# A change to a kernel

A Trainium2 kernel in raw Bass. Each change is traced through the code before it is run; then its result is given, and at the end why.

## The inputs

From the reference program:

~~~python
D_MODEL = 1024
BATCH = 1
SEQ = 512
DEPTH = 1
MIX_WIDTH = D_MODEL
MOBA_WIDTH = MIX_WIDTH // 2
MOBA_HEAD_DIM = 64
MOBA_HEADS = MOBA_WIDTH // MOBA_HEAD_DIM
MOBA_BLOCK = 256
MOBA_TOPK = 3
QUERY_CHUNK = 128
GDN_WIDTH = MIX_WIDTH - MOBA_WIDTH
GDN_HEAD_DIM = 128
GDN_HEADS = GDN_WIDTH // GDN_HEAD_DIM
GDN_CONV = 4
GDN_CHUNK = 64
IN_SPLITS = (MOBA_WIDTH,) * 4 + (GDN_WIDTH,) * 4 + (GDN_HEADS, GDN_HEADS)
IN_WIDTH = sum(IN_SPLITS)
RMS_EPS = 1e-6
NEG_INF = -1e30
A_HEADS = 4
A_DK = 128
A_DV = 128
A_CHUNK = 64
A_QK_W = A_HEADS * A_DK
A_V_W = A_HEADS * A_DV
B_HEADS = 8
B_KV_GROUPS = 2
B_HPG = B_HEADS // B_KV_GROUPS
B_HEAD_DIM = 64
B_Q_W = B_HEADS * B_HEAD_DIM
B_KV_W = B_KV_GROUPS * B_HEAD_DIM
CMP_LEN = 32
CMP_STRIDE = 16
CMP_HIDDEN = 256
SEL_LEN = 64
SEL_TOPK = 16
WINDOW = 512
Q_BLOCK = 128
FORCE_SCORE = 1e4
NEG = -1e30
ROPE_THETA = 500000.0
ROT_DIM = B_HEAD_DIM // 4
D_FF = 4 * D_MODEL
EPS = 1e-6
N_IN = int(sum(IN_SIZES))
def setup_inputs(seed=0):
    out = dict(first_inputs(seed))
    for name, value in second_inputs(seed + 1).items():
        if name != "x":
            out[name + "_2"] = value
    return out
def setup_inputs(seed=0):
    import zlib
    import numpy as np
    out = dict(_drawn_inputs(seed))
    spreads = {}
    factors = {'norm1_g_2': 5.4,
     'lb_param_2': 2.814,
     'hgrn_norm_g_2': 8.0,
     'cmp_pe_k_2': 8.0,
     'cmp_pe_v_2': 38.128,
     'cmp_w1_k_2': 2.87,
     'cmp_w2_k_2': 2.875,
     'norm2_g_2': 14.184,
     'final_g_2': 7.791}
    for name, (base, spread) in spreads.items():
        noise = np.random.default_rng([zlib.crc32(name.encode()), seed]).standard_normal(out[name].shape)
        drawn = base * np.exp(spread * noise) if base else spread * noise
        out[name] = __import__('jax').numpy.asarray(drawn.astype(out[name].dtype))
    for name, factor in factors.items():
        out[name] = (out[name] * factor).astype(out[name].dtype)
    return out
~~~

## The kernel

This version passes the check below. Parts that the changes do not touch are left out, as marked.

~~~python
from contextlib import ExitStack
import numpy as np
import concourse.bass as bass
from concourse import mybir
F32 = mybir.dt.float32
F32R = mybir.dt.float32r
I32 = mybir.dt.int32
ALU = mybir.AluOpType
ACT = mybir.ActivationFunctionType
AX = mybir.AxisListType.X
P = 128
T = 512
NT = T // P
D = 1024
KD = D // P
# ... lines 16 to 18 left out
H1, DH = 8, 64
HG, DG = 4, 128
N_CMP, CMP_C = 31, 32
# ... lines 22 to 64 left out
    at, out = 0, {}
# ... lines 66 to 82 left out
    row, col = np.arange(P)[:, None], np.arange(P)[None, :]
# ... lines 84 to 116 left out
def two_blocks(nc, units, consts, params, x, w_ba, norm_post, final_g, positions, pe_kv, w1_kv, w2_kv, out):
# ... lines 118 to 120 left out
    def sb(name, shape, dtype, at):
        return nc.alloc_sbuf_tensor_at(name, shape, dtype, offset=base + int(at * KB))
    with ctx:
# ... lines 124 to 128 left out
        SMALL = sb("small", [P, 384], F32, 14.5)
# ... lines 130 to 141 left out
        ident = const("ident")
# ... lines 143 to 162 left out
        for of_half, at in ((g_first, 0), (g_second, 1)):
# ... lines 164 to 175 left out
        aux = [nc.alloc_psum_tensor(f"aux{b}", [P, NC], F32) for b in range(4)]
# ... lines 177 to 190 left out
        flip_lo = sem("flip_lo")
# ... lines 192 to 210 left out
        def split_product(pe, bank, first_operand, second_operand, start, stop):
            (ah, al), (bh, bl) = first_operand, second_operand
            nc.tensor.matmul(bank, ah, bh, start=start, stop=False)
            nc.tensor.matmul(bank, ah, bl, start=False, stop=False)
            return nc.tensor.matmul(bank, al, bh, start=False, stop=stop)
        def weight_piece(pe, unit, j, b, k0, hi, lo, slab, first, last, tokens_out, halves=(0, 1)):
# ... lines 217 to 221 left out
            for kk in halves:
                k = k0 + kk
                cols = slice(b * P, (b + 1) * P)
# ... lines 225 to 246 left out
            def fill(n):
                end = min(at[0] + int(2 * n), 8 * units)
                while at[0] < end:
                    p, half = divmod(at[0], 2)
                    j, b = divmod(p, 4)
                    halves = (0, 1) if half == 0 and at[0] + 2 <= end else (half,)
                    weight_piece(pe, unit + j, j, b, 2 * j, hi, lo, slab, j == 0, j == units - 1, tokens_out, halves)
                    at[0] += len(halves)
# ... lines 255 to 260 left out
        def flip_chunk(pe, source, k, n):
            if n >= 4:
                pe.wait_ge(flip_lo, n - 3)
                pe.wait_ge(flip_hi, n - 3)
            for t in range(NT):
                done = nc.tensor.transpose(aux[k % 4][:, t * P:(t + 1) * P], source(t, k), ident)
            done.then_inc(flipped, 1)
        def flip_on_tensor(pe, source, chunks, count):
            for k in range(chunks):
                flip_chunk(pe, source, k, count + k)
        def residual_chunk(t, k):
            return X[:, t, k * P:(k + 1) * P]
        def weight_unit(pe, unit, j, hi, lo, slab, tokens_out, count):
            pe.wait_ge(flip_lo, count + 2 * j + 2)
            for b in range(4):
                weight_piece(pe, unit + j, j, b, 2 * j, hi, lo, slab, j == 0, j == UPS - 1, tokens_out)
        def opening_slab(pe, unit, slab, tokens_out, count, chunk_ready, rows):
# ... lines 278 to 280 left out
            pe.wait_ge(flip_lo, count + 2)
# ... lines 282 to 288 left out
            pe.wait_ge(flip_lo, count + KD)
            pe.wait_ge(consts_in, 16)
            pe.wait_ge(diag_ready, rows + 1)
            nc.tensor.matmul(aux[0][:], const("ones"), diag[:], start=True, stop=True).then_inc(row_summed, 1)
            weight_unit(pe, unit, 3, ht_hi, ht_lo, slab, tokens_out, count)
        def flip_hi_part(act, hi, chunks, count, weight, first=0):
            for k in range(first, chunks):
                act.wait_ge(flipped, count + k + 1)
                nc.scalar.activation(hi[:, k], aux[k % 4][:], ACT.Copy, scale=weight(k)).then_inc(flip_hi, 1)
        def flip_lo_chunk(eng, hi, lo, k, count, weight):
            eng.wait_ge(flip_hi, count + k + 1)
            nc.vector.scalar_tensor_tensor(out=lo[:, k], in0=aux[k % 4][:], scalar=weight(k),
                                           in1=hi[:, k].bitcast(F32), op0=ALU.mult,
                                           op1=ALU.subtract).then_inc(flip_lo, 1)
# ... lines 303 to 307 left out
        FLIP_A, FLIP_B = FLIP2 + KD, FLIP2 + KD + 4
# ... lines 309 to 318 left out
        def rstd_diagonal(step):
            for t in range(NT):
                done = nc.vector.tensor_scalar(diag[:, t * P:(t + 1) * P], ident, rstd[:, t:t + 1], None, ALU.mult)
# ... lines 322 to 324 left out
        def rstd_row(eng, rows):
            eng.wait_ge(row_summed, rows + 1)
            nc.vector.tensor_copy(R[:], aux[0][:]).then_inc(row_ready, 1)
            eng.wait_ge(row_ready, rows + 1)
        def small(a, n):
            return SMALL[:, a:a + n]
        ff_scale = small(348, 4)
        ss, rstd, tmp4 = small(0, 4), small(4, 4), small(8, 4)
        beta, gcol, ba, rkq, ssq = small(16, 16), small(32, 16), small(48, 32), small(80, 32), small(112, 32)
        eg, egl, dl, c_bk = small(144, 16), small(160, 16), small(176, 16), small(192, 16)
        c_kbg, c_kdec, c_rq = small(208, 16), small(224, 16), small(240, 16)
        half_ss, eps_col, deviation = small(340, 8), small(365, 1), small(366, 4)
        go_ss, go_rs, t32, nega = small(272, 16), small(288, 16), small(304, 32), small(336, 4)
        nmin, psum_, rs8 = small(0, 16), small(48, 16), small(80, 16)
# ... lines 339 to 353 left out
        def attention_on_tensor(pe, first, steps, B, score, values, fill):
            def scores(n):
# ... lines 356 to 363 left out
                score(n, B.scores[n % B.ring][:, :w], slice(t * P, (t + 1) * P), w).then_inc(scored, 1)
            def flip(n):
# ... lines 366 to 368 left out
                for j in range(n % NT + 1):
                    done = nc.tensor.transpose(B.flips[n % len(B.flips)][:, j * P:(j + 1) * P],
                                               B.pr[:, n % B.ring, j * P:(j + 1) * P], ident)
                done.then_inc(probs_flipped, 1)
            def weigh(n):
# ... lines 374 to 377 left out
                for j in range(t + 1):
                    done = nc.tensor.matmul(B.values[n % len(B.values)][:, :DH],
# ... lines 380 to 391 left out
        def attention_on_scalar(act, first, steps, B, beside):
            def move(n):
                w = (n % NT + 1) * P
                act.wait_ge(probs_flipped, first + n + 1)
                nc.scalar.activation(B.pt[:, n % 2, :w], B.flips[n % len(B.flips)][:, :w],
                                     ACT.Copy).then_inc(probs_out, 1)
            for n in range(steps + B.lag):
                if n < steps:
# ... lines 400 to 403 left out
                    nc.scalar.activation(B.pr[:, n % B.ring, :w], B.pr[:, n % B.ring, :w], ACT.Exp,
                                         scale=-1.0, bias=nmin[:, m:m + 1],
# ... lines 406 to 409 left out
        def attention_on_vector(eng, first, steps, B, step, stage, parts, opened, bias, gate, result, beside):
# ... lines 411 to 416 left out
            def negate(n):
# ... lines 418 to 422 left out
                nc.vector.tensor_tensor_reduce(
                    out=B.pr[:, n % B.ring, :w], in0=B.scores[n % B.ring][:, :w], in1=bias(n)[:, T - w:],
                    scale=1.0, scalar=3.0e38, op0=ALU.add, op1=ALU.min,
                    accum_out=nmin[:, m:m + 1]).then_inc(biased, 1)
            def finish(n):
# ... lines 428 to 435 left out
                nc.vector.scalar_tensor_tensor(out=result(n), in0=B.values[n % len(B.values)][:, :DH],
# ... lines 437 to 456 left out
        on = {n: sem(n) for n in names}
        def as_heads(bank):
            return bank[:].rearrange("p (h t) -> p h t", h=HG)
        def as_blocks(bank, rows=slice(0, P)):
            return bank[rows, 0:HG * DH].rearrange("p (h t) -> p h t", h=HG)
# ... lines 462 to 470 left out
        PB2 = sb("feature_major_2", [P, 16, T], F32, 96)
        PA2 = sb("token_major_2", [P, 3, NT, NC], F32, 128)
        VH, AG, VSW = PA2[:, 0], PA2[:, 1], PA2[:, 2]
# ... lines 474 to 481 left out
        pos = sb("positions_sb", [P, T], I32, 202)
        ks2 = sb("k_split_2", [P, 2, 2, T], F32R, 160)
        kt2 = sb("k_turned_2", [P, 2, 2, T], F32R, 136)
        kc2 = sb("cmp_tokens", [P, 2, 2, T], F32, 198)
        xc = sb("cmp_blocks", [P, 2, 2, 8, 2, CMP_C], F32, 176)
        w1 = sb("cmp_w1", [P, 2, 8, 256], F32, 96)
# ... lines 488 to 493 stand in the diff
        vcz = sb("cmp_values", [P, 2, 4, DH], F32, 134)
        lc = sb("cmp_logits", [P, NT, 8, CMP_C], F32, 184)
        pc = sb("cmp_probs", [P, NT, 8, CMP_C], F32, 188)
        pct = sb("cmp_probs_t", [P, NT, 2, P], F32, 192)
        q_st2 = [sb("q_split_even", [P, 2, T], F32R, 168), sb("q_split_odd", [P, 2, T], F32R, 128)]
        pr2 = sb("probs_2", [P, 2, T], F32, 172)
        pt2 = sb("probs_t_2", [P, 2, T], F32, 176)
        branch_banks = Banks([aux[0], aux[1]], [aux[2]], [aux[3]], pr2, pt2)
        gate_a = sb("gate_tanh_a", [P, 8, T], F32, 96)
# ... lines 503 to 511 left out
        last_y = [small(352 + t, 1) for t in range(NT)]
        c1, c2, h_ss, h_rs = small(16, 4), small(20, 4), small(32, 16), small(48, 16)
        neg_c1, decs = small(28, 4), (small(24, 4), small(12, 4))
        mn16, sm16 = small(64, 16), small(80, 16)
        names2 = ("x2_squares lb_in lb_tanh lb_done h_am gate_th h_th h_lf h_b h_exps h_tail h_et "
                 "h_kl h_ktflip h_ktm h_attn h_kv h_states h_o h_oa h_summed rot_ready rot_used roped "
                 "cmp_moved cmp_blocks hid_out hid4_ready cmp_kv cmp_z c_scores c_shift c_exp c_probs "
                 "c_flip k_split_2 c_flip_out c_values c_out sine m_merged mt_hi_s mt_lo_s x3_squares "
                 "square_s ffhi_s fflo_s x4_squares final_s final_n last_scale trig_in gate_tanh v_scaled g_silu ya_ready hid_zero ").split()
        for n in names2:
            on[n] = sem(n)
        pos_in, fin_in, pe_in, w2_in = sem("pos_in"), sem("fin_in"), sem("pe_in"), sem("w2_in")
        keys_turned = sem("keys_turned")
        w1_in = [sem(f"w1_in{j}") for j in range(2)]
        w1_used = sem("w1_used")
        CHUNKS = HG_CHUNK
        def chunked(buf):
# ... lines 529 to 535 stand in the diff
            nc.tensor.matmul(bank[:], const("rope_swap"), PB2[:, ch], start=True, stop=True)\
                .then_inc(on["rot_ready"], 1)
        def hgrn_head_on_tensor(pe, h, fill):
            KD, KT, QL, KL = (HB[f"{n}{h % 2}"] for n in ("KD", "KT", "QL", "KL"))
            fill(4)
            if h == 3:
                pe.wait_ge(on["rot_used"], 4)
# ... lines 543 to 545 left out
            for t in range(NT):
                done = nc.tensor.transpose(aux[0][:, t * P:(t + 1) * P], KL[:, t * P:(t + 1) * P], ident)
# ... lines 548 to 550 left out
            for t in range(NT):
                a, m, z = t * P, t * P + CHUNKS, (t + 1) * P
                qd = PB2[:, h]
# ... lines 554 to 581 left out
        def pe_second(pe):
            pe.wait_ge(flip_hi, FLIP2 - 2)
            pe.wait_ge(flip_lo, FLIP2 - 2)
            for t in range(NT):
                pe.wait_ge(on["post_done"], t + 1)
                for k in range(2):
                    done = nc.tensor.transpose(aux[k][:, t * P:(t + 1) * P], residual_chunk(t, k), ident)
# ... lines 589 to 591 left out
            pe.wait_ge(flip_lo, FLIP2 + 2)
# ... lines 593 to 600 left out
            pe.wait_ge(flip_lo, FLIP2 + 4)
# ... lines 602 to 605 left out
            pe.wait_ge(flip_lo, FLIP2 + 6)
            fill(4)
            pe.wait_ge(flip_lo, FLIP2 + 8)
# ... lines 609 to 612 left out
            weight_slab(pe, U_B2 + UPS, ht_hi, ht_lo, SLAB_B2 + 1, False)
            weight_slab(pe, U_AI, ht_hi, ht_lo, SLAB_AI, True)
            for b in range(4):
                pe.wait_ge(acc_out[b], SLAB_Q2)
            for h in range(HG):
                hgrn_head_on_tensor(pe, h, slab_in_pieces(pe, h * UPS + U_Q2, ht_hi, ht_lo, h + SLAB_Q2, h >= 2))
            fill = slab_in_pieces(pe, U_GATE, ht_hi, ht_lo, SLAB_GATE, False)
# ... lines 620 to 671 stand in the diff
                                                   pc[:, 2 * a + t, 4 * g:4 * g + 4], ident)
                done.then_inc(on["c_flip"], 1)
            for t in range(NT):
                pe.wait_ge(on["c_flip_out"], t // 2 + 1)
                if t >= 2:
                    pe.wait_ge(on["c_out"], t - 1)
                for g in range(2):
                    done = nc.tensor.matmul(aux[t % 2][:, g * 256:(g + 1) * 256], pct[:, t, g], vcz[:, g],
# ... lines 680 to 683 left out
            def branch_fill(n):
                for p in range(pieces_by(n - 1), pieces_by(n)):
                    if p < 48:
                        gates[p // 16](1)
                    else:
                        halves[(p - 48) // 8](1)
            def branch_values(n, j):
                a = n // STEPS * P + n // NT % 2 * DH
                return VSW[:, j, a:a + DH]
            def branch_score(n, bank, tokens, w):
                branch, group = n // STEPS, n // NT % 2
                q = q_st2[n // 8 % 2][:, group, tokens]
                nc.tensor.matmul(bank, q, ks2[:, branch, group, :w], start=True, stop=False)
                return nc.tensor.matmul(bank, q, kt2[:, branch, group, :w], start=False, stop=True)
# ... lines 698 to 700 left out
            flip_on_tensor(pe, lambda t, k: YB[:, t, k * P:(k + 1) * P], 4, FLIP_B)
            with pe.Fori(0, 2) as s:
                weight_slab(pe, s * 2 + (U_BR + 4), yb_hi, yb_lo, s + (SLAB_BR + 2), False, units=2,
                            operand=(flip_lo, FLIP_B))
# ... lines 705 to 738 left out
        def hgrn_exps_on_scalar(act, h):
# ... lines 740 to 745 left out
            nc.scalar.activation(HB[f"KD{h % 2}"][:], HB["B"][:], ACT.Exp, scale=-1.0).then_inc(on["h_exps"], 1)
# ... lines 747 to 749 left out
        def hgrn_head_on_scalar(act, h):
            act.wait_ge(on["h_ktflip"], h + 1)
            nc.scalar.activation(HB["KTM"][:], aux[0][:], ACT.Copy).then_inc(on["h_ktm"], 1)
            act.wait_ge(on["h_o"], h + 1)
            nc.scalar.activation(OA[:, :, h], aux[3][:].rearrange("p (t d) -> p t d", t=NT),
                                 ACT.Copy).then_inc(on["h_oa"], 1)
# ... lines 756 to 758 left out
        def act_second(act):
# ... lines 760 to 771 left out
            nc.scalar.activation(deviation, ss, ACT.Sqrt, scale=1.0 / D,
                                 bias=eps_col).then_inc(on["x2_squares"], 1)
            act.wait_ge(on["lb_in"], 1)
            nc.scalar.activation(c1, c1, ACT.Tanh, scale=0.5).then_inc(on["lb_tanh"], 1)
            for b in range(4):
                act.wait_ge(acc_out[b], SLAB_AI)
            nc.scalar.activation(PB2[:, 4:8], PB2[:, 4:8], ACT.Tanh, scale=0.5).then_inc(on["h_th"], 1)
            act.wait_ge(on["h_th"], 1)
            act.wait_ge(on["lb_done"], 1)
            for h in range(HG):
                nc.scalar.activation(LF[:, h], PB2[:, 4 + h], ACT.Ln, scale=c1[:, h:h + 1],
# ... lines 783 to 785 left out
            for b in range(4):
                wait_bank(act, b, SLAB_AI, U_AI + UPS - 1)
                nc.scalar.activation(VH[:, b], acc[b][:], ACT.Copy, scale=rstd[:, b:b + 1]).then_inc(acc_out[b], 1)
            act.wait_ge(on["trig_in"], 1)
            nc.scalar.activation(rope[:], rope[:], ACT.Sin).then_inc(on["sine"], 1)
            def move_tokens(kv, ch):
                for g in range(2):
                    src = PB2[g * DH:(g + 1) * DH, ch]
                    act.dma_start(kc2[0:DH, kv, g], src).then_inc(on["cmp_moved"], 16)
                    act.dma_start(kc2[DH:P, kv, g, 0:T - 1], src[:, 1:T]).then_inc(on["cmp_moved"], 16)
            for h in range(HG):
# ... lines 797 to 799 left out
                for b in range(4):
                    wait_bank(act, b, h + SLAB_Q2, h * UPS + (U_Q2 + UPS - 1))
                    if h >= 2:
                        nc.scalar.activation(PA2[:, h - 1, b], acc[b][:], ACT.Copy,
                                             scale=rstd[:, b:b + 1]).then_inc(acc_out[b], 1)
                    else:
                        nc.scalar.activation(PB2[:, h * 4 + (8 + b)], acc[b][:], ACT.Copy).then_inc(acc_out[b], 1)
# ... lines 807 to 810 left out
                    move_tokens(1, 15)
            for b in range(4):
                act.wait_ge(acc_out[b], SLAB_GATE)
            for ab in range(2):
                act.dma_start(w1[:, ab].rearrange("p a b -> p (a b)"), w1_kv[0, ab]).then_inc(w1_in[ab], 16)
            act.dma_start(pe[:].rearrange("p a b -> p (a b)"), pe_kv).then_inc(pe_in, 16)
            act.dma_start(w2[:].rearrange("p a b c -> p (a b c)"), w2_kv).then_inc(w2_in, 16)
# ... lines 818 to 823 stand in the diff
                        act.wait_ge(w1_used, ab + 1)
# ... lines 825 to 836 stand in the diff
                    flip_hi_part(act, ya_hi, 4, FLIP_A, lambda k: param("hgrn_norm"))
                    act.wait_ge(on["k_split_2"], 2)
                    act.dma_start(kt2[0:DH].bitcast(F32), ks2[DH:P].bitcast(F32)).then_inc(keys_turned, 16)
                    act.dma_start(kt2[DH:P].bitcast(F32), ks2[0:DH].bitcast(F32)).then_inc(keys_turned, 16)
            for a in range(2):
                half = slice(2 * a, 2 * a + 2)
                act.wait_ge(on["c_shift"], a + 1)
                nc.scalar.activation(pc[:, half], lc[:, half], ACT.Exp).then_inc(on["c_exp"], 1)
            for a in range(2):
                half = slice(2 * a, 2 * a + 2)
                act.wait_ge(on["c_flip"], a + 1)
                nc.scalar.activation(pct[:, half].rearrange("p t g q -> p (t g q)"), aux[2 + a][:],
                                     ACT.Copy).then_inc(on["c_flip_out"], 1)
            for t in range(NT):
                act.wait_ge(on["c_values"], t + 1)
                nc.scalar.activation(YB[:, t], aux[t % 2][:], ACT.Copy).then_inc(on["c_out"], 1)
            def gates_tanh(n, gate, at):
                for b in range(4):
                    act.wait_ge(acc_out[b], SLAB_GATE + n + 1)
                nc.scalar.activation(gate[:, at:at + 4], gate[:, at:at + 4], ACT.Tanh,
                                     scale=0.5).then_inc(on["gate_tanh"], 1)
            gates_tanh(0, gate_a, 0)
            def gates_beside(n):
                slab = pieces_by(n - 5) // 16
                if slab in (1, 2, 3) and pieces_by(n - 6) < 16 * slab:
                    gates_tanh(slab, *((gate_a, 4), (gate_b, 0), (gate_b, 4))[slab - 1])
            attention_on_scalar(act, SELECTED, 2 * STEPS, branch_banks, gates_beside)
            flip_hi_part(act, yb_hi, 4, FLIP_B, lambda k: 1.0)
            with act.Fori(0, 2) as s:
                for b in range(4):
                    act.wait_ge(on["m_merged"], s * 4 + (b + 1))
                    nc.scalar.activation(mt_hi[:, s * 4 + b], gate_b[:, s * 4 + b], ACT.Copy, scale=0.5)\
# ... lines 869 to 874 left out
            with act.Fori(0, FF_HALVES) as f:
                with act.Fori(0, FF1_SLABS) as i:
# ... lines 877 to 880 left out
                    for b in range(4):
                        act.wait_ge(on["square_s"], f * 16 + i * 4 + (b + 1))
                        nc.scalar.activation(ff_hi[:, i * 4 + b], ff_s[:, b], ACT.Copy).then_inc(on["ffhi_s"], 1)
            act.dma_start(fin_w[:], final_g).then_inc(fin_in, 16)
            nc.scalar.activation(small(364, 1), rstd[:, 0:1], ACT.Sqrt, scale=0.0)
# ... lines 886 to 890 left out
            def first_half_scaled(t):
                act.wait_ge(on["last_scale"], t + 1)
                nc.scalar.activation(xn[:, t, 0:NC], xn[:, t, 0:NC], ACT.Copy,
                                     scale=last_y[t]).then_inc(on["final_s"], 1)
            for t in range(NT):
                squares_of_half(0, t)
            for t in range(NT):
                squares_of_half(1, t)
                nc.scalar.activation(deviation[:, t:t + 1], half_ss[:, 4 + t:5 + t], ACT.Sqrt, scale=1.0 / D,
# ... lines 900 to 904 left out
        def dve_second(eng, step):
            V = nc.vector
            def mean_root(squares):
                eng.wait_ge(squares, NT)
                step(V.tensor_scalar(ss, ss, 1.0 / D, EPS, ALU.mult, ALU.add))
                rsqrt(step, ss, rstd, tmp4)
# ... lines 911 to 933 left out
            step(V.reciprocal(rstd, deviation))
            rstd_diagonal(step)
            rstd_row(eng, 1)
            def feature_slab_out(i):
                for b in range(4):
                    wait_bank(eng, b, i + SLAB_B2, i * UPS + (U_B2 + UPS - 1))
                    V.tensor_tensor(PB2[:, i * 4 + b], acc[b][:], R[:], ALU.mult).then_inc(acc_out[b], 1)
# ... lines 941 to 955 left out
            def rotary(bank, n):
                ch, turned = ROPED[n], rope_t[:, n % 2]
                eng.wait_ge(on["rot_ready"], n + 1)
                V.tensor_tensor(turned, bank[:], rope[:, 1], ALU.mult).then_inc(on["rot_used"], 1)
                step(V.tensor_tensor(PB2[:, ch], PB2[:, ch], rope[:, 0], ALU.mult))
                eng.wait_ge(on["rot_used"], n + 2)
                V.tensor_tensor(PB2[:, ch], PB2[:, ch], turned, ALU.add).then_inc(on["roped"], 1)
                eng.wait_ge(on["roped"], n + 1)
            def hgrn_gates_on_vector(h):
                B, E, KD, KT, QL, KL = HB["B"], HB["E"], *(HB[f"{n}{h % 2}"] for n in ("KD", "KT", "QL", "KL"))
                q, k, dec = PB2[:, h], PB2[:, 4 + h], decs[h % 2]
# ... lines 967 to 988 left out
                end = slice(CHUNKS - 1, CHUNKS)
# ... lines 990 to 996 left out
            def hgrn_head_on_vector(h):
                one, dec = slice(h, h + 1), decs[h % 2]
# ... lines 999 to 1022 left out
            for h in range(HG):
# ... lines 1024 to 1030 left out
                if h == 2:
                    for b in range(4):
                        eng.wait_ge(acc_out[b], SLAB_Q2 + 2)
                    V.tensor_tensor(PB2[:, 15], PB2[:, 15], R[:], ALU.mult).then_inc(on["v_scaled"], 1)
# ... lines 1035 to 1037 left out
            rotary(aux[0], N_ROPED - 1)
            V.memset(hid[:], 0.0).then_inc(on["hid_zero"], 1)
            step(V.memset(kcz[:], 0.0))
# ... lines 1041 to 1043 left out
            halves_of = (slice(0, DH), slice(DH, P))
            for g in range(2):
                step(V.tensor_copy(ks2[halves_of[g], :, g], PB2[halves_of[g], 13:15]))
            for g in range(2):
                V.tensor_tensor(ks2[halves_of[1 - g], :, g], PB2[halves_of[g], 13:15],
# ... lines 1049 to 1052 left out
            for kv in range(2):
                tokens = kc2[:, kv].rearrange("p g (c l two) -> p l (g c) two", l=8, two=2)[:, :, :, 0]
                for ab in range(2):
                    done = V.tensor_tensor(
                        xc[:, kv, ab].rearrange("p l g c -> p l (g c)"), tokens,
                        pe[:, kv, 8 * ab:8 * ab + 8].unsqueeze(2).to_broadcast([P, 8, 2 * CMP_C]), ALU.add)
                    if ab == 0:
                        step(done)
                done.then_inc(on["cmp_blocks"], 1)
            eng.wait_ge(on["g_silu"], 1)
            for t in range(NT):
                step(V.tensor_tensor(OA[:, t], OA[:, t], spread(h_rs[:, t * HG:(t + 1) * HG], DG), ALU.mult))
                step(V.tensor_tensor(AG[:, t], AG[:, t], OA[:, t].rearrange("p h d -> p (h d)"), ALU.mult))
            V.memset(vcz[:], 0.0).then_inc(on["ya_ready"], 1)
            eng.wait_ge(on["ya_ready"], 1)
            flip_lo_part(eng, ya_hi, ya_lo, 4, FLIP_A, lambda k: param("hgrn_norm"))
# ... lines 1069 to 1097 stand in the diff
            def per_row(column):
                return column.rearrange("p (t h) -> p t h", t=2)
            def each_column(column):
                return per_row(column).unsqueeze(3).to_broadcast([P, 2, 8, CMP_C])
            for a in range(2):
                half = slice(2 * a, 2 * a + 2)
                eng.wait_ge(on["c_scores"], a + 1)
                for t in range(2):
                    step(V.scalar_tensor_tensor(
                        out=lc[:, 2 * a + t], in0=aux[a][:].rearrange("p (t h c) -> p t h c", t=2, h=8)[:, t],
                        scalar=-DH ** -0.5, in1=tables_of("cmp_hide", a)[:, t], op0=ALU.mult, op1=ALU.add))
# ... lines 1109 to 1111 left out
            for a in range(2):
                half = slice(2 * a, 2 * a + 2)
                eng.wait_ge(on["c_exp"], a + 1)
                step(V.tensor_tensor(pc[:, half], pc[:, half], tables_of("cmp_keep", a), ALU.mult))
                step(V.tensor_reduce(per_row(sm16), pc[:, half], AX, ALU.add))
                step(V.tensor_scalar(sm16, sm16, 1e-30, None, ALU.max))
                step(V.reciprocal(sm16, sm16))
# ... lines 1119 to 1124 stand in the diff
                if part < 2:
                    return V.tensor_scalar(both[own, g], q[own], -DH ** -0.5, None, ALU.mult)
                return V.scalar_tensor_tensor(out=both[other, g], in0=q[own], scalar=-DH ** -0.5,
                                              in1=both[own, g].bitcast(F32), op0=ALU.mult, op1=ALU.subtract)
            for part in range(3):
                step(branch_stage(0, part))
            branch_stage(0, 3).then_inc(q_staged, 1)
            eng.wait_ge(on["c_out"], NT)
            def branch_a_out(s, b):
                if s == 0 and b == 0:
                    eng.wait_ge(on["gate_tanh"], 2)
                chunk = gate_a[:, s * 4 + b]
# ... lines 1137 to 1139 left out
            def banks_beside(n):
                for p in range(pieces_by(n - 3), pieces_by(n - 2)):
                    slab, at = divmod(p, 16)
                    half, part = divmod(p - 48, 8)
                    if slab < 3 and at >= 12:
                        scale_gate(slab + 1, at - 12, *((gate_a, 4), (gate_b, 0), (gate_b, 4))[slab])
# ... lines 1146 to 1149 left out
            def branch_gate(n):
                a = branch_head(n) * 3 + 1 + n // STEPS
                return sg[:, n % NT, a:a + 1]
            def branch_result(n):
                a = branch_head(n) * DH
                return YB[:, n % NT, a:a + DH]
# ... lines 1156 to 1165 left out
            with eng.Fori(0, 2) as s:
                for b in range(4):
# ... lines 1168 to 1172 left out
                    V.tensor_tensor(both, gate_a[:, s * 4 + b], TM[:, b % 2], ALU.add).then_inc(on["m_merged"], 1)
# ... lines 1174 to 1176 left out
            def add_to_residual(slab, last_unit, n, scale=None):
                for b in range(4):
                    wait_bank(eng, b, slab, last_unit)
                    cols = X[:, b, n * NC:(n + 1) * NC] if isinstance(n, int) else X[:, b, bass.ts(n, NC)]
                    if scale is None:
                        V.tensor_tensor(cols, cols, acc[b][:], ALU.add).then_inc(acc_out[b], 1)
                    else:
                        V.scalar_tensor_tensor(out=cols, in0=acc[b][:], scalar=scale[:, b:b + 1], in1=cols,
# ... lines 1185 to 1190 left out
            step(V.tensor_tensor(ff_scale, rstd, rstd, ALU.mult))
# ... lines 1192 to 1209 left out
            new = slice(NC, D)
# ... lines 1211 to 1227 left out
        def sp_rest(sp):
            rows = out.rearrange("(t p) d -> p t d", p=P)
            for t in range(NT):
# ... lines 1231 to 1235 left out
                sp.dma_start(rows[:, t], xn[:, t]).then_inc(stored, 16)
# ... lines 1237 to 1239 left out
        def _(sp):
            rows = x.rearrange("(t p) d -> p t d", p=P)
            def columns_in(q):
                cols = slice(q * 2 * P, (q + 1) * 2 * P)
                sp.dma_start(X[:, :, cols], rows[:, :, cols]).then_inc(x_in[q], 16)
# ... lines 1245 to 1266 left out
            for pair in range(4):
                sp.wait_ge(on["k_split_1"], pair + 1)
                turned = others_turned if pair else first_turned
                sp.dma_start(kt1[0:DH, pair].bitcast(F32), ks1[DH:P, pair].bitcast(F32)).then_inc(turned, 16)
                sp.dma_start(kt1[DH:P, pair].bitcast(F32), ks1[0:DH, pair].bitcast(F32)).then_inc(turned, 16)
# ... lines 1272 to 1274 left out
        def _(pool):
            def split(unit, i, j, reused, pieces):
# ... lines 1277 to 1285 left out
                else:
                    for kk in range(2):
                        for first in (0, NC // 2):
                            cols = slice(first, first + NC // 2)
# ... lines 1290 to 1320 left out
        def delta_tile_on_tensor(pe, n, fill):
            def per_head(bank, left, right, start=True, stop=True):
                for h in range(HG):
                    done = nc.tensor.matmul(bank[:, h * P:(h + 1) * P], left(h), right(h), start=start, stop=stop)
# ... lines 1325 to 1335 left out
            def per_block(bank, left, right):
                for h in range(HG):
                    for rows in blocks:
                        done = nc.tensor.matmul(bank[rows, h * DH:(h + 1) * DH], left[rows, h], right[rows, h],
# ... lines 1340 to 1342 left out
            for h in range(HG):
                for rows in blocks:
                    done = nc.tensor.matmul(aux[0][rows, h * DH:(h + 1) * DH], G["UB"][rows, h], ident[rows, rows],
# ... lines 1346 to 1362 left out
            for h in range(HG):
                done = nc.tensor.matmul(aux[1][lower, h * DH:(h + 1) * DH], G["CROSS"][upper, h], G["TB"][upper, h],
# ... lines 1365 to 1369 left out
            for h in range(HG):
                done = nc.tensor.matmul(aux[3][upper, h * DH:(h + 1) * DH], G["XS"][lower, h], G["U"][lower, h, DH:P],
# ... lines 1372 to 1393 left out
        def _(pe):
# ... lines 1395 to 1403 left out
            def flip_convolved(first, last):
                for n in range(first, last):
# ... lines 1406 to 1408 left out
                    for t in range(NT):
                        done = nc.tensor.transpose(aux[n % 2][:, t * P:(t + 1) * P],
                                                   PB[:, n, t * P:(t + 1) * P], ident)
# ... lines 1412 to 1457 left out
        def delta_tile_on_scalar(act, n, beside_root):
# ... lines 1459 to 1464 left out
            nc.scalar.activation(G["TB"][:], as_blocks(aux[0]), ACT.Copy).then_inc(on["t0_out"], 1)
            for m in range(6):
                rows = slice(0, P) if m < 5 else blocks[1]
                act.wait_ge(on["x_ready"], n * 6 + m + 1)
                nc.scalar.activation(G["XS"][rows], as_blocks(aux[1], rows), ACT.Copy).then_inc(on["x_out"], 1)
            act.wait_ge(on["wt_ready"], n + 1)
            nc.scalar.activation(G["WN"][:], aux[0][:], ACT.Copy, scale=-1.0).then_inc(on["wn_out"], 1)
            act.wait_ge(on["vn_ready"], n + 1)
            nc.scalar.activation(G["VN"][:], aux[1][:], ACT.Copy).then_inc(on["vn_out"], 1)
        @block.scalar
        def _(act):
# ... lines 1476 to 1491 left out
            def tokens_of(n):
# ... lines 1493 to 1497 left out
                elif n < 8:
                    nc.scalar.activation(sq[:, n - 4], aux[n % 2][:], ACT.Square).then_inc(on["g_square"], 1)
                    nc.scalar.activation(KM[:, n - 4], aux[n % 2][:], ACT.Copy).then_inc(on["g_copy"], 1)
                else:
                    nc.scalar.activation(VM[:, n - 8], aux[n % 2][:], ACT.Copy).then_inc(on["g_copy"], 1)
# ... lines 1503 to 1513 left out
            nc.scalar.activation(ba_row[0:8], aux[2][0:8, :], ACT.Copy).then_inc(on["ba_row_out"], 1)
# ... lines 1515 to 1519 left out
            nc.scalar.activation(heads(beta), bv[:, :, 0:4], ACT.Tanh, scale=0.5).then_inc(on["ba_tanh"], 1)
            nc.scalar.activation(nega, param("a_log", 0, HG), ACT.Exp).then_inc(on["ba_tanh"], 1)
            nc.scalar.activation(t32[:, 0:16], t32[:, 0:16], ACT.Exp, scale=-1.0).then_inc(on["ba_exps"], 1)
# ... lines 1523 to 1533 left out
            for b in range(4):
                wait_bank(act, b, SLAB_DZ, U_DZ + UPS - 1)
                nc.scalar.activation(DZ[:, b], acc[b][:], ACT.Copy, scale=rstd[:, b:b + 1]).then_inc(acc_out[b], 1)
# ... lines 1537 to 1540 left out
            def tile_on_scalar(n, by_token, beside_root=lambda: None):
                delta_tile_on_scalar(act, n, beside_root)
                for b in range(4):
                    wait_bank(act, b, n + SLAB_Q1, n * UPS + (U_Q1 + UPS - 1))
                    if by_token:
                        nc.scalar.activation(PA[:, n + -2, b], acc[b][:], ACT.Copy,
                                             scale=rstd[:, b:b + 1]).then_inc(acc_out[b], 1)
                    else:
                        nc.scalar.activation(PB[:, n * 4 + (12 + b)], acc[b][:], ACT.Copy).then_inc(acc_out[b], 1)
# ... lines 1550 to 1580 left out
        def _(eng):
# ... lines 1582 to 1739 left out
                    step(V.tensor_tensor(G["S"][:], G["S"][:], spread(egl[:, four], DG), ALU.mult))
                    step(V.tensor_tensor(G["S"][:], G["S"][:], as_heads(aux[3]), ALU.add))
# ... lines 1742 to 1813 left out
            for t in range(NT):
# ... lines 1815 to 1817 left out
                V.reciprocal(rstd[:, t:t + 1], deviation[:, t:t + 1]).then_inc(acc_out[t], 1)
# ... lines 1819 to 1827 left out
def kernel(**inputs):
# ... lines 1829 to 1833 left out
    kv = w2[:, 2560:3328]
    gate = w2[:, 3352:5400]
    at = lambda m, *starts: [m[:, c:c + NC] for c in starts]
# ... lines 1837 to 1863 left out
    w1 = np.stack([a["cmp_w1_k_2"][0], a["cmp_w1_v_2"][0]]).reshape(2, 2, 8, P, 256).transpose(0, 1, 3, 2, 4)
# ... lines 1865 to 1886 left out
~~~

## The check

Each version is built for the chip and then run in the instruction-level simulator with its race detector on. The run must end, and the outputs must be finite and agree with the reference within bounds. A version can fail by a data race, a semaphore race, a deadlock, NaN or inf, wrong values, a read of memory that it has not written, or a refusal by the build. The simulator fills memory that was never written with NaN and refuses most reads of bytes that still belong to an earlier tile.

## Change 1, to the kernel above

~~~diff
--- before.py
+++ after.py
@@ -488,6 +488,9 @@
         w2 = sb("cmp_w2", [P, 2, 2, P], F32, 128)
         hid4 = sb("cmp_hidden_4", [P, 2, 2, 4, CMP_C], F32, 130)
         hid = sb("cmp_hidden", [P, 2, 2, 2, CMP_C], F32, 132)
+        hraw = [sb("cmp_hidden_rows_k", [P, P], F32, 198), sb("cmp_hidden_rows_v", [P, P], F32, 204)]
+        hid_rows = [slice(hh * DH, hh * DH + 2 * CMP_C - 1) for hh in range(2)]
+        hid_bank = [aux[2], aux[1]]
         pe = sb("cmp_positions", [P, 2, 16], F32, 133)
         kcz = sb("cmp_keys", [P, 2, CMP_C], F32, 133.25)
         sg = sb("branch_gates", [P, NT, N_GATE], F32, 133.5)
@@ -529,7 +532,7 @@
             return buf[:].rearrange("p (t c s) -> p t c s", c=2, s=CHUNKS)
         ROPED = (12, 13, 14, 8, 9, 10, 11)
         N_ROPED = len(ROPED)
-        GATES_AHEAD, SPARED = 7, 9
+        GATES_AHEAD, SPARED = 9, 7
         def pieces_by(n):
             return GATES_AHEAD if n < 0 else min(GATES_AHEAD + n + 1 - (n + 1) // SPARED, 64)
         def rotate(pe, bank, ch):
@@ -620,52 +623,65 @@
             fill(1)
             pe.wait_ge(on["rot_used"], N_ROPED)
             rotate(pe, aux[0], ROPED[-1])
-            fill(10)
-            for kv in range(2):
-                pe.wait_ge(on["cmp_blocks"], kv + 1)
-                if kv:
-                    pe.wait_ge(on["rot_used"], N_ROPED + 1)
+            fill(12)
+            def hidden_products(kv):
                 for ab in range(2):
                     pe.wait_ge(w1_in[ab], 16 * (kv + 1))
-                    for hh in range(2):
-                        for lp in range(8):
-                            bank = aux[2 * (1 - kv) + hh]
-                            o = bank[:, 0:2 * CMP_C].rearrange("p (g c) -> p g c", g=2)[:, :, 0:N_CMP]
-                            done = nc.tensor.matmul(o, w1[:, ab, lp, hh * P:(hh + 1) * P],
-                                                    xc[:, kv, ab, lp, :, ab:ab + N_CMP],
+                    for lp in range(8):
+                        for hh in range(2):
+                            done = nc.tensor.matmul(hid_bank[kv][hid_rows[hh], 0:P],
+                                                    xc[:, kv, ab, lp].rearrange("p g c -> p (g c)")
+                                                    [:, ab:ab + 2 * CMP_C - 1],
+                                                    w1[:, ab, lp, hh * P:(hh + 1) * P],
                                                     start=ab == 0 and lp == 0, stop=ab == 1 and lp == 7)
                     done.then_inc(w1_used, 1)
-                if kv == 0:
-                    fill(4)
-                    pe.wait_ge(on["ya_ready"], 1)
-                    pe.wait_ge(on["hid_out"], 1)
-                    flip_on_tensor(pe, lambda t, k: AG[:, t, k * P:(k + 1) * P], 4, FLIP_A)
-                    fill(1)
-                    pe.wait_ge(flip_lo, FLIP_A + 2)
-            pe.wait_ge(flip_lo, FLIP_A + 4)
+            def hidden_flip(kv):
+                pe.wait_ge(on["hid_out"], 2 * kv + 1)
+                nc.tensor.transpose(hid_bank[kv][:, P:2 * P], hraw[kv][:], ident).then_inc(w1_used, 1)
+            pe.wait_ge(on["cmp_blocks"], 1)
+            hidden_products(0)
+            fill(1)
+            hidden_flip(0)
+            fill(2)
+            pe.wait_ge(on["ya_ready"], 1)
+            pe.wait_ge(on["hid_out"], 2)
+            flip_on_tensor(pe, lambda t, k: AG[:, t, k * P:(k + 1) * P], 4, FLIP_A)
+            pe.wait_ge(on["cmp_blocks"], 2)
+            pe.wait_ge(on["rot_used"], N_ROPED + 1)
+            pe.wait_ge(flip_lo, FLIP_A + 2)
+            hidden_products(1)
+            pe.wait_ge(flip_lo, FLIP_A + 3)
             pe.wait_ge(w2_in, 16)
             for hh in range(2):
                 done = nc.tensor.matmul(aux[2][:, 0:2 * CMP_C], w2[:, 0, hh], hid[:, 0, hh], start=hh == 0,
                                         stop=hh == 1)
+            done.then_inc(on["cmp_kv"], 1)
             gates = [slab_in_pieces(pe, U_GATE + UPS * n, ht_hi, ht_lo, SLAB_GATE + n, False)
                      for n in range(1, GATE_SLABS)]
-            gates[0](2)
+            gates[0](1)
+            hidden_flip(1)
+            pe.wait_ge(flip_lo, FLIP_A + 4)
+            pe.wait_ge(on["cmp_z"], 1)
+            for t in range(NT):
+                for c in range(4):
+                    if t == 2 and c == 0:
+                        pe.wait_ge(on["hid_out"], 4)
+                    o = aux[t // 2][:].rearrange("p (t g c k) -> p t c g k", t=2, g=2, c=4)[:, t % 2, c]
+                    done = nc.tensor.matmul(o, PB2[:, 8 + c, t * P:(t + 1) * P], kcz[:], start=True, stop=True)
+                if t % 2:
+                    done.then_inc(on["c_scores"], 1)
             pe.wait_ge(on["hid4_ready"], 1)
             for g in range(2):
                 for hh in range(2):
                     done = nc.tensor.matmul(aux[3][:, g * DH:(g + 1) * DH], hid4[:, hh, g], w2[:, 1, hh, 0:DH],
                                             start=hh == 0, stop=hh == 1)
             done.then_inc(on["cmp_kv"], 1)
-            pe.wait_ge(on["cmp_z"], 1)
-            for t in range(NT):
-                for c in range(4):
-                    o = aux[t // 2][:].rearrange("p (t g c k) -> p t c g k", t=2, g=2, c=4)[:, t % 2, c]
-                    done = nc.tensor.matmul(o, PB2[:, 8 + c, t * P:(t + 1) * P], kcz[:], start=True, stop=True)
-                if t % 2:
-                    done.then_inc(on["c_scores"], 1)
             gates[0](GATES_AHEAD - 2)
             for a in range(2):
                 pe.wait_ge(on["c_probs"], a + 1)
+                if a:
+                    gates[0](1)
+                    pe.wait_ge(on["cmp_z"], 2)
                 for t in range(2):
                     for g in range(2):
                         done = nc.tensor.transpose(aux[2 + a][:, (2 * t + g) * P:(2 * t + g + 1) * P],
@@ -818,6 +834,7 @@
             nc.scalar.activation(AG, AG, ACT.Silu).then_inc(on["g_silu"], 1)
             nc.scalar.activation(sg[:], VSW[:, :, 2 * P:2 * P + N_GATE], ACT.Tanh, scale=0.5)\
                 .then_inc(on["gate_th"], 1)
+            nc.scalar.activation(small(364, 1), rstd[:, 0:1], ACT.Gelu_apprx_tanh, scale=0.0)
             for kv in range(2):
                 if kv == 0:
                     for ab in range(2):
@@ -825,12 +842,15 @@
                         act.dma_start(w1[:, ab].rearrange("p a b -> p (a b)"), w1_kv[1, ab])\
                             .then_inc(w1_in[ab], 16)
                 else:
-                    act.wait_ge(w1_used, 4)
+                    act.wait_ge(w1_used, 5)
                 act.wait_ge(on["hid_zero"], 1)
+                nc.scalar.activation(hraw[kv][:], hid_bank[kv][:, 0:P], ACT.Copy).then_inc(on["hid_out"], 1)
+                act.wait_ge(w1_used, 3 * kv + 3)
                 for hh in range(2):
+                    first = P + hh * DH
                     done = nc.scalar.activation(
                         hid[:, kv, hh, :, 0:N_CMP],
-                        aux[2 * (1 - kv) + hh][:, 0:2 * CMP_C].rearrange("p (g c) -> p g c", g=2)[:, :, 0:N_CMP],
+                        hid_bank[kv][:, first:first + DH].rearrange("p (g c) -> p g c", g=2)[:, :, 0:N_CMP],
                         ACT.Gelu_apprx_tanh)
                 done.then_inc(on["hid_out"], 1)
                 if kv == 0:
@@ -1069,29 +1089,32 @@
             def scale_gate(n, b, gate, at):
                 wait_bank(eng, b, SLAB_GATE + n, U_GATE + UPS * n + UPS - 1)
                 V.tensor_tensor(gate[:, at + b], acc[b][:], R[:], ALU.mult).then_inc(acc_out[b], 1)
-            eng.wait_ge(w1_used, 3)
-            for b in range(2):
+            eng.wait_ge(w1_used, 4)
+            for b in range(4):
                 scale_gate(0, b, gate_a, 0)
-            eng.wait_ge(on["hid_out"], 2)
+            eng.wait_ge(on["cmp_kv"], 1)
+            for g in range(2):
+                rows = slice(g * DH, (g + 1) * DH)
+                done = V.tensor_copy(kcz[rows, g], aux[2][rows, g * CMP_C:(g + 1) * CMP_C])
+                if g == 0:
+                    step(done)
+            done.then_inc(on["cmp_z"], 1)
+            eng.wait_ge(on["gate_th"], 1)
+            step(V.tensor_scalar(sg[:], sg[:], 0.5, 0.5, ALU.mult, ALU.add))
+            eng.wait_ge(on["hid_out"], 4)
             for hh in range(2):
                 done = V.tensor_copy(hid4[:, hh], hid[:, 1, hh].unsqueeze(2).to_broadcast([P, 2, 4, CMP_C]))
                 if hh == 0:
                     step(done)
             done.then_inc(on["hid4_ready"], 1)
-            eng.wait_ge(on["gate_th"], 1)
-            step(V.tensor_scalar(sg[:], sg[:], 0.5, 0.5, ALU.mult, ALU.add))
-            eng.wait_ge(on["cmp_kv"], 1)
-            for g in range(2):
-                rows = slice(g * DH, (g + 1) * DH)
-                step(V.tensor_copy(kcz[rows, g], aux[2][rows, g * CMP_C:(g + 1) * CMP_C]))
-            for h in range(4):
-                rows = slice(h * CMP_C, (h + 1) * CMP_C)
-                done = V.tensor_copy(vcz[rows, :, h], aux[3][rows, 0:2 * DH].rearrange("p (g d) -> p g d", g=2))
-                if h < 3:
-                    step(done)
-            done.then_inc(on["cmp_z"], 1)
-            for b in range(2, 4):
-                scale_gate(0, b, gate_a, 0)
+            def values_four_times():
+                eng.wait_ge(on["cmp_kv"], 2)
+                for h in range(4):
+                    rows = slice(h * CMP_C, (h + 1) * CMP_C)
+                    done = V.tensor_copy(vcz[rows, :, h], aux[3][rows, 0:2 * DH].rearrange("p (g d) -> p g d", g=2))
+                    if h < 3:
+                        step(done)
+                done.then_inc(on["cmp_z"], 1)
             def tables_of(name, a):
                 table = const(name)[:, 2 * a * CMP_C:2 * (a + 1) * CMP_C].rearrange("p (t c) -> p t c", t=2)
                 return table.unsqueeze(2).to_broadcast([P, 2, 8, CMP_C])
@@ -1119,6 +1142,8 @@
                 step(V.tensor_tensor(per_row(sm16), per_row(sm16),
                                      sg[:, half].rearrange("p t (h b) -> p t h b", b=3)[:, :, :, 0], ALU.mult))
                 V.tensor_tensor(pc[:, half], pc[:, half], each_column(sm16), ALU.mult).then_inc(on["c_probs"], 1)
+                if a == 0:
+                    values_four_times()
             def branch_stage(pair, part):
                 g, q, both = part % 2, PB2[:, 8 + pair % 4], q_st2[pair % 2]
                 own, other = halves_of[g], halves_of[1 - g]
~~~

### Trace

1. The diff in order.
- New names: `hraw` (two [P,128] F32 at 198 and 204), `hid_rows` (0:63 and 64:127), `hid_bank` = aux[2], aux[1].
- `GATES_AHEAD, SPARED` go from 7, 9 to 9, 7.
- PE: compression products swap operands and land token-major; `hidden_flip` transposes them back. Fills are recounted. The key product, scores and value product are reordered, and `cmp_z` is awaited at 1 and then 2.
- ACT: a dummy Gelu into small(364,1); the wait on `w1_used` moves from 4 to 5; `hraw` copies; Gelu reads columns 128:256.
- DVE: waits are renumbered; `kcz` is copied first; `values_four_times` runs after the first `c_probs`.

2. Product shapes. `xc[:, kv, ab, lp]` is [P,2,32], flattened to 64 columns, then `[:, ab:ab + 63]`. For output row g*32+c the column is g*32+c+ab, which is the old `xc[..., g, c+ab]`. Row 31 mixes groups when ab=1, but Gelu takes only `[:, :, 0:N_CMP]`, c = 0..30. The moving operand is `w1[:, ab, lp, hh*P:(hh+1)*P]`, 128 columns, so row hh*64+g*32+c holds 128 hidden units. The transpose gives partition = unit and column 128+hh*64+g*32+c, and Gelu's `first = P + hh * DH` matches.

3. Do the two interleaved groups hh=0 and hh=1 in one bank clear each other's bits? Each opens with start at ab=0, lp=0. Rows 0..62 use quadrants 0 and 1; rows 64..126 use quadrants 2 and 3. The Trainium skill's PSUM page says `first_mm` clears the bank only on the quadrants written, so groups in different quadrants are independent. Output starts of 0 and 64 are legal column tiles.

4. `hraw[kv]` copies all 128 rows, while rows 63 and 127 have no matmul output. Are they unwritten? `flip_chunk` transposes fill 128 partitions by 512 columns of every aux bank earlier (aux[k % 4]), so stale values exist there; nothing printed makes them non-finite. Through the transpose they land in columns 63 and 127 of the result, c=31 of g=1, which Gelu skips. Clearing bits leaves the data, and the scores are likewise read after later starts in their bank.

5. Does `hraw` overlay live bytes? `kc2` is 8 KiB at 198: kv=0 holds 198..202, kv=1 holds 202..206. `hraw[0]` at 198..198.5 is written after `w1_used` 2, which follows PE's wait `cmp_blocks` 1; that increment sits on the second add, with the first under `step`. `hraw[1]` at 204..204.5 lies in kv=1, and is written after `w1_used` 5, behind `cmp_blocks` 2. Lines 503 to 511 may place other buffers there and are left out; printed neighbours end clear (pos 202..204, pct 192..196).

6. `w1_used` counts: products(0) 1, 2; flip(0) 3; products(1) 4, 5; flip(1) 6. ACT waits ab+1 (1, 2) before reloading w1, then `3*kv+3` = 3 before Gelu 0; for kv=1 it waits 5, then 6. All agree. DVE waits 4 before writing gate_a[0:4], bytes 96..104, which are w1[:,0]; count 4 is the end of its last use. w1[:,1] at 104..112 is overwritten by slab 1 only after DVE's `hid_out` 4, hence after 5.

7. `hid_out` counts: copy 1, Gelu 2, copy 3, Gelu 4. PE flip(kv) waits 1 and 3; the AG flips wait 2; scores t=2 and DVE wait 4. Each increment comes from ACT in order.

8. Banks, PE against readers.
- AG flips write aux[2] at k=2, after `hid_out` 2. They use aux[0] after `ya_ready`, which follows DVE's last `rotary`.
- products(1) into aux[1] waits `flip_lo` FLIP_A+2, so chunk k=1 was read by both ACT and DVE.
- The key product into aux[2] waits FLIP_A+3, chunk k=2.
- Scores t=0,1 use aux[0], t=2,3 use aux[1] after `hid_out` 4, when both Gelu reads are done.
- The value product into aux[3] follows FLIP_A+4.
- `pc` transposes: a=0 into aux[2] after `cmp_z` 1, which covers the `kcz` copies; a=1 into aux[3] after `cmp_z` 2, which covers the `vcz` copies.
No unordered pair appears.

9. Is there a cycle? PE needs acc_out[0] for `gates[0](1)`, supplied by DVE after `w1_used` 4, which PE has already passed. DVE waits `cmp_kv` 1, issued before that gate piece. DVE then waits `hid_out` 4, needing flip(1), which PE issues before it waits on `cmp_z`, and ACT needs only `w1_used` 5 and 6. `hid4_ready` precedes DVE's `c_scores` wait, and PE issues scores before waiting on `hid4_ready`. DVE's `values_four_times` waits `cmp_kv` 2; PE issues that product before it waits for `c_probs` 1. PE's a=1 wait on `cmp_z` 2 is met before `c_probs` 2. No loop closes.

10. Fill counts. The gate slab has 16 pieces: 1+12+1+2 = 16, against 1+10+4+1 before. Slab 1 ahead: 1+(9-2)+1 = 9 = GATES_AHEAD. `pieces_by`: n=-1 gives 9; n=0 gives 10; n=6 gives 9+7-1 = 15; n=22 gives 9+23-3 = 29; n=62 gives 9+63-9 = 63; n=63 gives 9+64-9 = 64. The old formula also gave 63 and 64 at the end, so the tail on DVE and ACT is unchanged. Pieces grow by 0 or 1 per step, so `gates_beside` crosses 16, 32 and 48 once each, and `banks_beside` begins at piece 9, below its first action at 12. Slab outputs move up by one or two steps: piece 28 falls at n=22 instead of n=23. Where gate_b lies is left out, so a hazard from that shift cannot be shown.

11. Moved reads. `kcz` is zeroed under `step` and its first copy is under `step`, so `cmp_z` 1 covers both before PE reads it. `vcz` is zeroed before `ya_ready`, filled before `cmp_z` 2, and first read by PE after that. `sg` is scaled on DVE under `step`, ahead of its use with `sm16`. hid column 31 keeps the memset zero through `hid_zero`. q_st2 odd (128..132) overlies w2 and hid4, but pair 1 is staged after DVE's `cmp_kv` 2 and `c_out` waits.

12. The dummy Gelu writes small(364,1), beside `eps_col` at 365 without touching it; rstd is settled and was already ACT's scale for VH. Zero scale gives a finite value that no printed line reads.

13. Forecast: the riskiest new access is the scores' write to aux[1] beside ACT's Gelu reads, closed by `pe.wait_ge(on["hid_out"], 4)`. The remaining doubt is unseen placement around 198..206 and gate_b. Every printed count and index agrees, so a pass is expected.

Verdict before the run: it passes the check (chance of passing: 84 in 100).

### Result

The version passed the check. It also gave the right result on a Trainium2 chip.

## Why change 1 passed

A near version failed with a data race:

~~~text
PsumBankConflict: PSUM bank conflict (core 0): PE WRITE(aux2) and the earlier PE WRITE(aux2) both use PSUM bank 6, partitions 0-31, and nothing orders them: the earlier instruction is PE instruction #2940 and engine PE is only synchronized with PE instructions through #2933. PSUM collision: two Tensor Engine matmuls from different row tiles (stationary operands at SBUF partitions 0 and 64, tiling mode 64x128) write the same PSUM bank quadrant (partitions 0-127 and 0-127) without ordering. The PE array runs different row tiles of one tiling mode concurrently; on trn2 this is NRT error 1004 (PSUM_COLLISION) at 4 or more fp32 columns per matmul and silently wrong sums at 1-2 columns.
[cut]
~~~

From that version to this one:

~~~diff
--- before.py
+++ after.py
@@ -638,9 +638,5 @@
             def hidden_flip(kv):
                 pe.wait_ge(on["hid_out"], 2 * kv + 1)
-                for hh in range(2):
-                    rows, first = hid_rows[hh], P + hh * DH
-                    done = nc.tensor.transpose(hid_bank[kv][:, first:first + 2 * CMP_C - 1], hraw[kv][rows],
-                                               ident[rows, rows])
-                done.then_inc(w1_used, 1)
+                nc.tensor.transpose(hid_bank[kv][:, P:2 * P], hraw[kv][:], ident).then_inc(w1_used, 1)
             pe.wait_ge(on["cmp_blocks"], 1)
             hidden_products(0)
@@ -849,7 +845,5 @@
                     act.wait_ge(w1_used, 5)
                 act.wait_ge(on["hid_zero"], 1)
-                for hh in range(2):
-                    done = nc.scalar.activation(hraw[kv][hid_rows[hh]], hid_bank[kv][hid_rows[hh], 0:P], ACT.Copy)
-                done.then_inc(on["hid_out"], 1)
+                nc.scalar.activation(hraw[kv][:], hid_bank[kv][:, 0:P], ACT.Copy).then_inc(on["hid_out"], 1)
                 act.wait_ge(w1_used, 3 * kv + 3)
                 for hh in range(2):
~~~

The place that could most easily have broken is `hidden_flip`, which turns the token-major rows back. The passing version issues one instruction, `nc.tensor.transpose(hid_bank[kv][:, P:2 * P], hraw[kv][:], ident)`, whose operand spans all 128 partitions.

The near version issued two transposes, from `hraw[kv][rows]` with `ident[rows, rows]`, rows starting at 0 and 64. Both wrote all 128 partitions of one bank. The message names that: "stationary operands at SBUF partitions 0 and 64, tiling mode 64x128", both writing aux2, bank 6, partitions 0-127. Different columns do not help. The rule stands in the message and in the Trainium skill's PSUM page: different row tiles may not access one bank at the same time, and software must order them.

The single transpose reads rows 63 and 127 of `hraw` as well, and the ACT copy now takes the whole `hraw[kv][:]`. Those two rows carry older bank contents into columns 63 and 127 of the turned block, which Gelu's `[:, :, 0:N_CMP]` skips. That the old contents do no harm is supported by the simulator pass and the correct chip result.

The compression products also share a bank, but contract over all 128 partitions and write disjoint output quadrants, 0-1 and 2-3, which the skill page allows.

The trace in hindsight. Steps 3, 4 and 8 carry the outcome. Step 3 clears the two output column tiles. Step 4 covers rows 63 and 127 and their skipped columns. Step 8 asks only about "PE against readers" and never tests PE against PE by row tile, the hazard of the near version; the single full-height transpose has none.

One sentence of the trace is false, in step 10: "Slab outputs move up by one or two steps". Among the gate slabs' outputs, that holds for pieces 12 to 15, 28 to 31, 44 and 47, but pieces 45 and 46 fall at n=42 and n=43 under both formulas and do not move. The outcome does not turn on it.

Steps 5 and 10 rested on left-out placements; the pass settles those doubts for this version.

To carry over. When a transpose or matmul is split by operand rows, check whether the pieces start at different SBUF partitions in one tiling mode and write the same PSUM bank and quadrants: queue order on the Tensor engine does not order different row tiles of one tiling mode.
